# A change to a kernel

A Trainium2 kernel in Tile. Each change is traced through the code before it is run; then its result is given, and at the end why.

## The inputs

From the reference program:

~~~python
D_MODEL = 1024
BATCH = 1
SEQ = 512
DEPTH = 4
N_MIXERS = 3
CHUNK = 64
LN_EPS = 1e-5
RMS_EPS = 1e-6
L2_EPS = 1e-6
DN_ALPHA = (2 * DEPTH) ** 0.25
DN_BETA = (8 * DEPTH) ** -0.25
D_FF = ((8 * D_MODEL + 3 * 256 - 1) // (3 * 256)) * 256
GDN_DK = 128
GDN_DV = 128
GDN_HEADS = D_MODEL // GDN_DK
GDN_KEY = GDN_HEADS * GDN_DK
GDN_VAL = GDN_HEADS * GDN_DV
GDN_CONV = 4
GDN_QKV = 2 * GDN_KEY + GDN_VAL
GDN_IN = GDN_QKV + GDN_VAL + 2 * GDN_HEADS
HGRN_DK = 128
HGRN_HEADS = D_MODEL // HGRN_DK
HGRN_DV = D_MODEL // HGRN_HEADS
HGRN_IN = 4 * D_MODEL
GLA_HEADS = 4
GLA_KEY = D_MODEL // 2
GLA_DK = GLA_KEY // GLA_HEADS
GLA_VAL = D_MODEL
GLA_DV = GLA_VAL // GLA_HEADS
GLA_RANK = 16
GLA_TAU = 16.0
GLA_IN = 2 * GLA_KEY + 2 * GLA_VAL + GLA_RANK
N_GDN = (DEPTH + 2) // 3
N_HGRN = (DEPTH + 1) // 3
N_GLA = DEPTH // 3
kernel_name = "hybrid_gdn_hgrn2_gla_deepnorm"
F32 = jnp.float32
~~~

## The kernel

This version passes the check below. Parts that the changes do not touch are left out, as marked.

~~~python
from contextlib import ExitStack
from itertools import chain, repeat
import concourse.bass as bass
import concourse.tile as tile
from concourse import mybir
from concourse._compat import with_exitstack
F32 = mybir.dt.float32
F32R = mybir.dt.float32r
I32 = mybir.dt.int32
U8 = mybir.dt.uint8
AF = mybir.ActivationFunctionType
ALU = mybir.AluOpType
AX = mybir.AxisListType
PSUM = bass.MemoryType.PSUM
P = 128
T = 512
D = 1024
NT = T // P
KD = D // P
DEPTH = 4
DFF = 2816
NF = DFF // P
ALPHA = (2 * DEPTH) ** 0.25
LN_EPS = 1e-5
RMS_EPS = 1e-6
L2_EPS = 1e-6
H = 8
DK = 128
SCALE = DK ** -0.5
GLA_H = 4
GLA_TAU = 16.0
RSQRT_MAGIC = float(0x5F3759DF)
class Net:
    def __init__(self, ctx, tc, a, out):
        self.tc, self.nc, self.a, self.out = tc, tc.nc, a, out
        pool = lambda name, bufs, **kw: ctx.enter_context(tc.tile_pool(name=name, bufs=bufs, **kw))
        self.cp = pool("const", 1)
        self.raw = pool("raw", 2)
        self.wsp = pool("wsplit", 4)
        self.xp = pool("xT", 1)
        self.ar = pool("arena", 1)
        self.rawx = pool("rawx", 2)
        self.col = pool("cols", 2)
        self.mid = pool("mid", 1)
        self.dr = pool("dram", 2, space=bass.MemoryType.DRAM)
        self.acc = pool("acc", 4, space=PSUM)
        self.mx = pool("mx", 4, space=PSUM)
        self.n = 0
        self.deferred, self.late, self.lmask = [], [], None
        self.lo_eng = self.nc.vector
        self.xT = tuple(self.xp.tile([P, KD, T], F32R, name=n) for n in ("xTh", "xTl"))
        self.consts()
    def nm(self, s):
        self.n += 1
        return f"{s}_{self.n}"
    NRES = 8
    BUFS = {"st": 22, "sv": 5, "tr": 3, "on": 2, "vz": 6, "yy": 4}
    def t2(self, tag, shape=(P, 512), dt=F32, s="t"):
        return self.ar.tile(list(shape), dt, tag=tag, name=self.nm(s), bufs=self.BUFS[tag])
    def big(self, dt=F32):
        return self.ar.tile([P, 4, 512], dt, tag="nt", name=self.nm("nt"), bufs=2)
    def small(self, shape, dt=F32, tag=None, s="c", bufs=None):
        kw = {"bufs": bufs} if bufs else {}
        return self.col.tile(list(shape), dt, tag=tag or s, name=self.nm(s), **kw)
    def bank(self, pool, shape, s="ps"):
        return pool.tile(list(shape), F32, tag="b", name=self.nm(s))
    def consts(self):
        nc, cp = self.nc, self.cp
        V, G = nc.vector, nc.gpsimd
        c = lambda shape, dt, name: cp.tile(shape, dt, tag=name, name=name)
        self.ident = c([P, P], F32, "ident")
        G.memset(self.ident, 0.0)
        G.affine_select(out=self.ident, in_=self.ident, pattern=[[-1, P]], compare_op=ALU.not_equal,
                        fill=1.0, base=0, channel_multiplier=1)
        self.sel = c([40, H], F32R, "sel")
        V.tensor_tensor(self.sel, self.ident[:40, 0:H], self.ident[:40, 32:32 + H], ALU.add)
        self.ones = c([P, P], F32, "ones")
        G.memset(self.ones, 1.0)
        self.incl = c([P, P], F32, "incl")
        G.affine_select(out=self.incl, in_=self.ones, pattern=[[1, P]], compare_op=ALU.is_ge,
                        fill=0.0, base=0, channel_multiplier=-1)
        self.strict = c([P, P], F32, "strict")
        V.tensor_tensor(self.strict, self.incl, self.ident, ALU.subtract)
        pi = self.t2("sv", (P, 1), I32, s="pi")
        G.iota(pi, pattern=[[0, 1]], base=0, channel_multiplier=1)
        pm = c([P, 1], I32, "pm")
        V.tensor_scalar(pm, pi, 31, None, ALU.bitwise_and)
# ... lines 88 to 93 left out
        G.affine_select(out=self.eye16, in_=self.eye16, pattern=[[1, 16], [-1, 16]],
                        compare_op=ALU.not_equal, fill=1.0, base=0, channel_multiplier=0)
    def level_masks(self):
        V, G = self.nc.vector, self.nc.gpsimd
        xi, pi = (self.t2("sv", (P, P), I32, s="xp") for _ in range(2))
        G.iota(xi, pattern=[[1, P]], base=0, channel_multiplier=0)
        G.iota(pi, pattern=[[0, P]], base=0, channel_multiplier=1)
        V.tensor_tensor(xi, xi, pi, ALU.bitwise_xor)
        xf, tmp = (self.t2("sv", (P, P), s="mt") for _ in range(2))
        V.tensor_copy(xf, xi)
        self.lmask = {}
        for b in (1, 2, 4, 8):
            m = self.cp.tile([P, P // 2], U8, tag=f"lm{b}", name=f"lm{b}")
            V.tensor_scalar(tmp, xf, float(b), None, ALU.is_ge)
            V.tensor_tensor(tmp, tmp, self.strict, ALU.mult)
            odd = lambda t: t.rearrange("p (n e b) -> p n e b", e=2, b=b)[:, :, 1, :]
            V.scalar_tensor_tensor(m.rearrange("p (n b) -> p n b", b=b), odd(xf), float(2 * b), odd(tmp),
                                   ALU.is_lt, ALU.mult)
            self.lmask[b] = m
    def rsqrt(self, dst, x, n, key):
        V = self.nc.vector
        w = self.small([P, 3, n], F32, tag=f"rsq{key}", s="rsq")
        a, b, y = w[:, 0], w[:, 1], w[:, 2]
        V.tensor_scalar(y.bitcast(I32), x.bitcast(I32), -0.5, RSQRT_MAGIC, ALU.mult, ALU.add)
        for it in range(3):
            V.tensor_tensor(a, y, y, ALU.mult)
            V.scalar_tensor_tensor(b, a, -0.5, x, ALU.mult, ALU.mult)
            V.scalar_tensor_tensor(dst if it == 2 else y, b, 1.5, y, ALU.add, ALU.mult)
    def split_w(self, raw, shape, eng=None):
        nc = self.nc
        hi = self.wsp.tile(shape, F32R, tag="hi", name=self.nm("whi"))
        nc.scalar.copy(hi, raw)
        lo = self.wsp.tile(shape, F32R, tag="lo", name=self.nm("wlo"))
        (eng or nc.vector).tensor_tensor(lo, raw, hi.bitcast(F32), ALU.subtract)
        return hi, lo
    def load(self, view, shape):
        raw = self.raw.tile(shape, F32, tag="raw", name=self.nm("wraw"))
        self.nc.sync.dma_start(raw, view)
        return raw
    def funits(self, w, c0, n=2, eng=None):
        raw = self.load(w[:, c0:c0 + n * P].rearrange("(k p) c -> p k c", p=P), [P, KD, n * P])
        for j in range(n):
            yield self.split_w(raw[:, :, j * P:(j + 1) * P], [P, KD, P], eng)
    def narrow(self, view):
        nc = self.nc
        raw = self.mid.tile([P, KD, 16], F32, tag="rawb", name=self.nm("rawb"))
        nc.sync.dma_start(raw, view.rearrange("(k p) c -> p k c", p=P))
        wt = self.t2("sv", (P, KD, 48), F32R, s="wn")
        nc.gpsimd.memset(wt.bitcast(F32), 0.0)
        nc.vector.tensor_copy(wt[:, :, 0:16], raw)
        nc.vector.tensor_tensor(wt[:, :, 32:48], raw, wt[:, :, 0:16].bitcast(F32), ALU.subtract)
        return wt, None
    def proj2(self, w, c0):
        for wt in self.funits(w, c0):
            yield self.proj(wt)
    def mm3(self, out, a, b, start, stop):
        mm = self.nc.tensor.matmul
        (ah, al), (bh, bl) = a, b
        mm(out, ah, bl, start=start, stop=False)
        mm(out, ah, bh, start=False, stop=False)
        mm(out, al, bh, start=False, stop=stop)
    def proj(self, wt, m=P):
        ps = self.bank(self.acc, [P, T], "pj")
        self.proj_cols(ps, wt, slice(0, T), m)
        return ps
    def proj_cols(self, ps, wt, s, m=P):
        (wh, wl), (xh, xl) = wt, self.xT
        if wl is None:
            for k in range(KD):
                for x in (xl, xh):
                    self.nc.tensor.matmul(ps[:m, s], wh[:, k], x[:, k, s], start=k == 0 and x is xl,
                                          stop=k == KD - 1 and x is xh)
            return
        for k in range(KD):
            self.mm3(ps[:m, s], (wh[:, k], wl[:, k]), (xh[:, k, s], xl[:, k, s]), k == 0, k == KD - 1)
    def begin(self, wts):
        yield
        pss = [self.bank(self.acc, [P, T], "pj") for _ in wts]
        for i, (ps, (wt, m)) in enumerate(zip(pss, wts)):
            self.proj_cols(ps, wt, slice(0, 256), m)
            if i < 3:
                yield
        for ps, (wt, m) in zip(pss, wts):
            self.proj_cols(ps, wt, slice(256, 512), m)
        return pss
    def put_xT(self, i, src, e, gb=None):
        nc = self.nc
        xh, xl = self.xT
        ps = self.bank(self.mx, [P, 4, P], "xtp")
        for k in range(4):
            nc.tensor.transpose(ps[:, k], src[:, k * P:(k + 1) * P], self.ident)
        dst = (slice(None), slice(4 * e, 4 * e + 4), slice(i * P, (i + 1) * P))
# ... lines 186 to 197 left out
    def get_x(self):
        x = []
        for i in range(NT):
            x.append([self.t2("st", s="x") for _ in range(2)])
            for e in range(2):
                self.nc.sync.dma_start(x[i][e], self.x_dram[i * P:(i + 1) * P, e * 512:(e + 1) * 512])
        return x
    def early(self, unit):
        while self.late:
            self.late.pop(0)()
        return unit()
    def load_x(self):
        self.x_dram = self.a["x"][0]
        x = []
        def load(i):
            x.append([self.t2("st", s="x") for _ in range(2)])
            for e in range(2):
                self.nc.sync.dma_start(x[i][e], self.x_dram[i * P:(i + 1) * P, e * 512:(e + 1) * 512])
        def tr(i):
            for e in range(2):
                self.put_xT(i, x[i][e], e)
        load(0), load(1)
        with self.tc.manual_schedule(engines={mybir.EngineType.PE, mybir.EngineType.Activation}):
# ... lines 221 to 229 left out
            next(self.nxt)
    def split_w1(self, raw, dst):
        nc = self.nc
        hi, lo = dst
        nc.scalar.copy(hi, raw)
        nc.vector.tensor_tensor(lo, raw, hi.bitcast(F32), ALU.subtract)
        return hi, lo
# ... lines 237 to 254 left out
    def mm_tok(self, ps, i, kt, wt, start, stop):
        s = slice(i * P, (i + 1) * P)
        self.mm3(ps, (kt[0][:, s], kt[1][:, s]), wt, start, stop)
    def vblock(self, w, c0, dst):
        ps = [self.bank(self.acc, [P, 512], "vp") for _ in range(NT)]
        xh, xl = self.xT
        for k, wt in self.kblocks(w[:, c0:c0 + 512], 0, 0, KD):
            for i in range(NT):
                self.mm_tok(ps[i], i, (xh[:, k], xl[:, k]), wt, k == 0, k == KD - 1)
            if k == KD - 1:
                for i in range(NT):
                    self.nc.scalar.copy(dst[:, i], ps[i])
            if k % 2:
                yield
    def down_part(self, kt, w, k0, dh, pool, alpha):
        ps = [self.bank(pool, [P, 512], "dn") for _ in range(NT)]
        k1 = k0 + len(kt)
        for k, wt in self.kblocks(w, dh, k0, k1):
            for i in range(NT):
                self.mm_tok(ps[i], i, kt[k - k0], wt, k == k0, k == k1 - 1)
        for i in range(NT):
            self.add_x(ps[i], i, dh, alpha)
    def add_x(self, ps, i, dh, alpha):
        s = self.x[i][dh]
        self.nc.vector.scalar_tensor_tensor(s, s, alpha, ps, ALU.mult, ALU.add)
        return s
    def down_norm(self, kt, w, k0, pools, alpha, g, b, to_dram, to_out, rtags):
        nc, V = self.nc, self.nc.vector
        n = len(kt)
        lnw = []
        for v in (g, b):
            for e in range(2):
                t = self.t2("vz", s="lnw")
                nc.gpsimd.dma_start(t, v[e * 512:(e + 1) * 512].partition_broadcast(P))
                lnw.append(t)
        if not to_out:
            gb = self.columns(self.rows([v.rearrange("(k p) -> k p", p=P) for v in (g, b)]), "lngb")
        stats = self.small([P, NT, 2, 6], s="bnst")
        self.down_part(kt, w, k0, 0, pools[0], alpha)
        for i in range(NT):
            V.bn_stats(stats[:, i, 0], self.x[i][0])
        ps = [self.bank(pools[1], [P, 512], "dn") for _ in range(NT)]
        kr = n - self.NRES
        for k, wt in self.kblocks(w, 1, k0, k0 + kr):
            for i in range(NT):
                self.mm_tok(ps[i], i, kt[k - k0], wt, k == k0, False)
        res = list(self.kblocks(w, 1, k0 + kr, k0 + n, rtags))
        next(self.nxt)
        if to_dram:
            self.x_dram = self.dr.tile([T, D], F32, tag="xd", name=self.nm("xd"))
        def norm(i):
            V.bn_stats(stats[:, i, 1], self.add_x(ps[i], i, 1, alpha))
            c = self.small([P, 5], s="lnc", bufs=4)
            V.bn_aggr(c[:, 0:2], stats[:, i])
            V.tensor_scalar(c[:, 2:3], c[:, 1:2], LN_EPS, None, ALU.add)
            self.rsqrt(c[:, 3:4], c[:, 2:3], 1, "ln")
            V.scalar_tensor_tensor(c[:, 4:5], c[:, 0:1], -1.0, c[:, 3:4], ALU.mult, ALU.mult)
            for e in range(2):
                r = self.x[i][e]
                if i == NT - 1 and e == 0:
                    V.tensor_scalar(r, r, c[:, 0:1], c[:, 3:4], ALU.subtract, ALU.mult)
                else:
                    nc.scalar.activation(r, r, AF.Identity, bias=c[:, 4:5], scale=c[:, 3:4])
        def affine(i):
            last = to_out and i == NT - 1
            for e in range(2):
                r = self.x[i][e]
                if last:
                    for c, eng in (((slice(0, 512), V),) if e == 0 else ((slice(0, 256), V), (slice(256, 512), nc.gpsimd))):
                        eng.tensor_tensor(r[:, c], r[:, c], lnw[e][:, c], ALU.mult)
                        eng.tensor_tensor(r[:, c], r[:, c], lnw[2 + e][:, c], ALU.add)
                else:
                    (V if to_out and i < 2 else nc.gpsimd).tensor_tensor(r, r, lnw[e], ALU.mult)
                    nc.gpsimd.tensor_tensor(r, r, lnw[2 + e], ALU.add)
                if to_out or to_dram:
                    dst = self.out[0] if to_out else self.x_dram
                    nc.sync.dma_start(dst[i * P:(i + 1) * P, e * 512:(e + 1) * 512], r)
        def down(i, k1, k2):
            for k, wt in res[k1:k2]:
                self.mm_tok(ps[i], i, kt[k - k0], wt, k == k0, k == k0 + n - 1)
        def tr(i):
            for e in range(2):
                self.put_xT(i, self.x[i][e], e, gb)
        with self.tc.manual_schedule(engines={mybir.EngineType.PE}):
            for i in range(NT):
                cut = 0 if to_out or i < 2 else i - 1
                down(i, 0, cut)
                if cut:
                    tr(i - 2)
                down(i, cut, None)
                norm(i)
            if not to_out:
                next(self.nxt)
                tr(2)
                next(self.nxt)
                tr(3)
                next(self.nxt)
        for i in range(NT):
            affine(i)
    def ffn(self, layer, last):
        nc, a = self.nc, self.a
        w_in, w_dn = a["ffn_w_in"][layer], a["ffn_w_down"][layer]
        kt = []
        gu, uu = (self.funits(w_in, c0, eng=self.lo_eng) for c0 in (0, DFF))
        pss = yield from self.begin([(next(gu), P), (next(gu), P), (next(uu), P)])
        pss.append(self.proj(next(uu)))
        def up(f0, f1, pss=None):
            for f in range(f0, f1, 2):
                big = self.big(F32R) if f - f0 < 4 else None
                if pss is None or f > f0:
                    pss = [*self.proj2(w_in, f * P), *self.proj2(w_in, DFF + f * P)]
                for j in range(2):
                    s = self.t2("tr", s="sg")
                    nc.scalar.activation(s, pss[j], AF.Silu)
                    nc.vector.tensor_tensor(s, s, pss[2 + j], ALU.mult)
                    kt.append(self.split_t(s, "vz" if f + j == 11 else "st", big and (big[:, 2 * j], big[:, 2 * j + 1])))
        up(0, 12, pss)
        for dh in range(2):
            self.down_part(kt[:12], w_dn, 0, dh, self.mx, ALPHA)
        up(12, NF)
        self.down_norm(kt[12:], w_dn, 12, (self.mx, self.mx), 1.0, a["ffn_ln_g"][layer], a["ffn_ln_b"][layer],
                       not last, last, ("yy", "sv"))
    def out_proj(self, ys, w, layer):
        def parts():
            for h, y in enumerate(chain(ys, self.flush())):
                hi, lo = self.xT[0][:, h], self.xT[1][:, h]
                self.nc.scalar.copy(hi, y)
                self.nc.vector.tensor_tensor(lo, y, hi.bitcast(F32), ALU.subtract)
                yield hi, lo
        self.x = self.get_x()
        self.down_norm(Lazy(parts(), KD), w, 0, (self.acc, self.mx), ALPHA, self.a["mix_ln_g"][layer],
                       self.a["mix_ln_b"][layer], False, False, ("nt", "sv"))
    def split_t(self, s, tag, dst):
        hi, lo = dst or (self.t2(tag, dt=F32R, s="hhi"), self.t2(tag, dt=F32R, s="hlo"))
        self.nc.scalar.copy(hi, s)
        self.nc.vector.tensor_tensor(lo, s, hi.bitcast(F32), ALU.subtract)
        return hi, lo
    def rows(self, views):
        n = sum(v.shape[0] for v in views)
        st = self.mid.tile([n, P], F32, tag="stage", name=self.nm("stage"))
        r = 0
        for v in views:
            self.nc.gpsimd.dma_start(st[r:r + v.shape[0], :], v)
            r += v.shape[0]
        return st
    def columns(self, st, tag):
        n = st.shape[0]
        ps = self.bank(self.mx, [P, n], "stp")
        self.nc.tensor.transpose(ps, st, self.ident[:n, :n])
        t = self.mid.tile([P, n], F32, tag=tag, name=self.nm(tag))
        self.nc.vector.tensor_copy(t, ps)
        return t
    def tok(self, src, dst=None):
        ps = self.bank(self.mx, [P, NT, P], "tp")
        for i in range(NT):
            self.nc.tensor.transpose(ps[:, i], src[:, i * P:(i + 1) * P], self.ident)
        if dst is not None:
            self.nc.scalar.copy(dst, ps)
        return ps
    def head_stats(self, on, ss, i):
        junk = self.small([P, P], s="junk", bufs=2)
        self.nc.scalar.activation(junk, on, AF.Square, accum_out=ss[:, i:i + 1])
    def finish(self, heads, ss, dv, nw, tag, facs=None):
        nc, V, G = self.nc, self.nc.vector, self.nc.gpsimd
# ... lines 419 to 423 left out
        else:
            V.tensor_scalar(c[:, 0], ss, SCALE * SCALE / dv, RMS_EPS, ALU.mult, ALU.add)
        self.rsqrt(c[:, 1], c[:, 0], n * NT, "o")
        if facs is not None:
            V.scalar_tensor_tensor(c[:, 1], c[:, 1], SCALE, facs[0], ALU.mult, ALU.mult)
        else:
            V.tensor_scalar(c[:, 1], c[:, 1], SCALE, None, ALU.mult)
        todo = [(on, k, e) for k, (ons, gates) in enumerate(heads) for e, on in enumerate(ons)]
        for (on, k, e), eng in zip(todo, (V, G)):
            eng.tensor_tensor(on, on, c[:, 1, k * NT:(k + 1) * NT, None].broadcast_to([P, NT, P]), ALU.mult)
        self.deferred += [(on, nw[e], heads[k][1][e], tag) for on, k, e in todo]
    def flush(self):
        todo, self.deferred = self.deferred, []
        for on, nw, gate, tag in todo:
            pt = self.bank(self.mx, [P, T], "ytp")
            for i in range(NT):
                self.nc.tensor.transpose(pt[:, i * P:(i + 1) * P], on[:, i], self.ident)
            y = self.t2(tag, s="y")
            gate = gate[0][gate[1]]
            self.nc.vector.scalar_tensor_tensor(y, pt, nw, gate, ALU.mult, ALU.mult)
            yield y
    def gdn(self, layer, j):
        nc, a = self.nc, self.a
        V, S, G, mm = nc.vector, nc.scalar, nc.gpsimd, nc.tensor.matmul
        w = a["gdn_w_in"][j]
        wn = self.narrow(w[:, 4096:4112])
        cw = self.rows([a["gdn_conv_w"][j].rearrange("t (f p) -> (t f) p", p=P), a["gdn_norm_w"][j:j + 1, :]])
        par = self.mid.tile([P, 2, H], F32, tag="par", name=self.nm("par"))
        nc.gpsimd.dma_start(par[:, 0], a["gdn_a_log"][j].partition_broadcast(P))
        nc.gpsimd.dma_start(par[:, 1], a["gdn_dt_bias"][j].partition_broadcast(P))
        qu, ku = (self.funits(w, c0, eng=self.lo_eng) for c0 in (0, 1024))
        pb, *pre = yield from self.begin([(wn, 48), (next(qu), P), (next(qu), P), self.early(lambda: (next(ku), P))])
        pre = [pre[:2], (p for p in [pre[2], None])]
        with self.tc.high_priority():
            ba = self.t2("tr", s="ba")
            ba_copy = S.copy(ba[:48], pb[:48])
            pb = self.bank(self.mx, [P, NT, 48], "bat")
            for i in range(NT):
                nc.tensor.transpose(pb[:, i], ba[:48, i * P:(i + 1) * P], self.ident[:48, :48])
            pt = self.small([P, NT, 16], s="bat", bufs=1)
            V.tensor_copy(pt, pb[:, :, 32:48])
            V.tensor_tensor(pt, pt, pb[:, :, 0:16], ALU.add)
            cw = self.columns(cw, "cw")
            HC = H * NT
            names = ["beta", "y", "n", "e", "s", "s2", "p", "G", "Gl", "dl", "gam", "b2", "irk", "fac"]
            cols = self.mid.tile([P, len(names), HC], F32, tag="gcols", name=self.nm("gcols"))
            C = {nme: cols[:, k] for k, nme in enumerate(names)}
            C |= {"eG": C["s"], "neG": C["s2"], "fac2": C["p"]}
            hv = lambda t: t.rearrange("p (h c) -> p h c", c=NT)
            S.activation(hv(C["beta"]), pt[:, :, 0:8].rearrange("p c h -> p h c"), AF.Exp, scale=-1.0)
            V.tensor_scalar(C["beta"], C["beta"], 1.0, None, ALU.add)
            V.reciprocal(C["beta"], C["beta"])
            bc = lambda t: t[:, :, None].broadcast_to([P, H, NT])
            y, n, e, s, s2, p = (C[k] for k in ("y", "n", "e", "s", "s2", "p"))
            V.tensor_tensor(hv(y), pt[:, :, 8:16].rearrange("p c h -> p h c"), bc(par[:, 1]), ALU.add)
            V.scalar_tensor_tensor(n, y, -1.0, y, ALU.mult, ALU.min)
            S.activation(e, n, AF.Exp)
            with self.tc.issue_after(ba_copy.ins):
                S.activation(par[:, 0], par[:, 0], AF.Exp)
            V.tensor_scalar(s2, e, 2.0, None, ALU.add)
            V.reciprocal(s, s2)
            V.tensor_tensor(s, s, e, ALU.mult)
            V.tensor_tensor(s2, s, s, ALU.mult)
            V.tensor_scalar(p, s2, 1.0 / 15.0, None, ALU.mult)
            for k in (13, 11, 9, 7, 5, 3):
                V.scalar_tensor_tensor(p, p, 1.0 / k, s2, ALU.add, ALU.mult)
            V.scalar_tensor_tensor(p, p, 1.0, s, ALU.add, ALU.mult)
            V.tensor_scalar(n, y, 0.0, None, ALU.max)
            V.scalar_tensor_tensor(n, p, 2.0, n, ALU.mult, ALU.add)
            V.scalar_tensor_tensor(hv(e), hv(n), -1.0, bc(par[:, 0]), ALU.mult, ALU.mult)
            pg = self.bank(self.mx, [P, 2, HC], "pg")
            mm(pg[:, 0], self.incl, e, start=True, stop=True)
            mm(pg[:, 1], self.ones, e, start=True, stop=True)
            V.tensor_copy(cols[:, 7:9], pg)
            V.tensor_tensor(C["dl"], C["Gl"], C["G"], ALU.subtract)
            S.activation(C["dl"], C["dl"], AF.Exp)
            S.activation(C["gam"], C["Gl"], AF.Exp)
            S.activation(C["eG"], C["G"], AF.Exp)
            V.tensor_scalar(C["neG"], C["eG"], -1.0, None, ALU.mult)
            pr = self.bank(self.mx, [H, T], "prow")
            for i in range(NT):
                nc.tensor.transpose(pr[:, i * P:(i + 1) * P], hv(C["G"])[:, :, i], self.ident)
            gr = self.mid.tile([40, T], F32R, tag="grh", name=self.nm("gr"))
            G.memset(gr.bitcast(F32), 0.0)
            S.copy(gr[:H], pr)
            V.tensor_tensor(gr[32:32 + H], pr, gr[:H].bitcast(F32), ALU.subtract)
        def conv(ps, tile_no, dst):
            raw = self.rawx.tile([P, T + 3], F32, tag="rawx", name=self.nm("rawx"))
            G.memset(raw[:, 0:3], 0.0)
            S.copy(raw[:, 3:], ps)
            wc = lambda t: cw[:, t * 24 + tile_no:t * 24 + tile_no + 1]
            S.activation(dst, ps, AF.Copy, scale=wc(3))
            silus()
            for t in (2, 1, 0):
                V.scalar_tensor_tensor(dst, raw[:, t:t + T], wc(t), dst, ALU.mult, ALU.add)
            pending.append(dst)
        def silus():
            while pending:
                t = pending.pop()
                S.activation(t, t, AF.Silu)
        pending = []
        ys = []
        NB, NPAR = 4, 2
        def decays(b):
            nt4, dms = self.big().rearrange("p h (c t) -> p h c t", t=P), []
            for lh in range(NB):
                h = b * NB + lh
                gb = self.bank(self.mx, [P, T], "gb")
                mm(gb, self.sel[:, h:h + 1].broadcast_to([40, P]), gr, start=True, stop=True)
                dm = self.t2("st", (P, NT, P), s="dm")
                for i in range(NT):
                    V.tensor_scalar(dm[:, i], gb[:, i * P:(i + 1) * P], hv(C["G"])[:, h, i:i + 1], 0.0,
                                    ALU.subtract, ALU.min)
                S.activation(dm, dm, AF.Exp)
                G.tensor_tensor(nt4[:, lh], dm, self.strict[:, None, :].broadcast_to([P, NT, P]), ALU.mult)
                G.tensor_tensor(dm, dm, self.incl[:, None, :].broadcast_to([P, NT, P]), ALU.mult)
                dms.append(dm)
            return nt4, dms
        ahead = decays(0)
        for b in range(H // NB):
            nt4, dms = ahead
            ss = self.small([P, 2, NB * NT], s="ssqk")
            nb2 = self.small([P, NB * NT], s="nb2")
            st = {}
            for h0 in range(b * NB, b * NB + NB, 2):
                qs, ks = [], []
                for n, (lst, c0, t0) in enumerate(((qs, 0, 0), (ks, 1024, 8))):
                    for e, ps in enumerate(pre[n] if h0 == 0 else self.proj2(w, c0 + h0 * P)):
                        if ps is None:
                            ps = self.proj(next(ku))
                        lst.append(self.t2("st", s="qk"))
                        conv(ps, t0 + h0 + e, lst[-1])
                silus()
                if h0 == NB:
                    ys += self.flush()
                for h in (h0, h0 + 1):
                    q, k = qs[h - h0], ks[h - h0]
                    lh = h - b * NB
                    nt, dm = nt4[:, lh], dms[lh]
                    for src, dst in ((k, nt), (q, dm)):
                        pk = self.bank(self.mx, [P, NT, P], "kk")
                        for i in range(NT):
                            sl = slice(i * P, (i + 1) * P)
                            mm(pk[:, i], k[:, sl], src[:, sl], start=True, stop=True)
                        V.tensor_tensor(dst, pk, dst, ALU.mult)
                    kd = self.t2("st", (P, NT, P), s="kd")
                    for n_src, src in enumerate((k, q)):
                        ptk = self.tok(src)
                        if src is k:
                            V.tensor_tensor(kd, ptk, hv(C["dl"])[:, h, :, None].broadcast_to([P, NT, P]), ALU.mult)
                        for i in range(NT):
                            junk = self.small([P, P], s="junk", bufs=2)
                            S.activation(junk, ptk[:, i], AF.Square,
                                                 accum_out=ss[:, n_src, lh * NT + i:lh * NT + i + 1])
                    st[h] = (k, q, dm, kd)
                bs = slice(h0 * NT, (h0 + 2) * NT)
                ls = slice((h0 - b * NB) * NT, (h0 - b * NB + 2) * NT)
                se = self.small([P, 2, 2 * NT], s="sse")
                rs = self.small([P, 2, 2 * NT], s="rsk")
                V.tensor_scalar(se, ss[:, :, ls], L2_EPS, None, ALU.add)
                self.rsqrt(rs.rearrange("p a b -> p (a b)"), se.rearrange("p a b -> p (a b)"), 4 * NT, "qk")
                V.tensor_tensor(C["b2"][:, bs], rs[:, 0], rs[:, 0], ALU.mult)
                V.tensor_tensor(C["b2"][:, bs], C["b2"][:, bs], C["beta"][:, bs], ALU.mult)
                V.tensor_scalar(nb2[:, ls], C["b2"][:, bs], -1.0, None, ALU.mult)
                for e, eng in enumerate((G, V)):
                    lh = h0 - b * NB + e
                    eng.tensor_tensor(nt4[:, lh], nt4[:, lh],
                                      nb2[:, lh * NT:(lh + 1) * NT, None].broadcast_to([P, NT, P]), ALU.mult)
                V.tensor_copy(C["fac"][:, bs], rs[:, 1])
                V.tensor_tensor(C["fac2"][:, bs], rs[:, 1], rs[:, 1], ALU.mult)
                V.tensor_tensor(C["irk"][:, bs], se[:, 0], rs[:, 0], ALU.mult)
            vz = {}
            def values():
                for h0 in range(b * NB, b * NB + NB, 2):
                    for e, ps in enumerate(self.proj2(w, 2048 + h0 * P)):
                        vf = self.t2("tr", s="vf")
                        conv(ps, 16 + h0 + e, vf)
# ... lines 601 to 604 left out
                        G.tensor_tensor(vk, vk, C["irk"][:, hi, None].broadcast_to([P, NT, P]), ALU.mult)
# ... lines 606 to 618 left out
            def steps(h):
                k, q, am, kd = st[h]
                vk, zg = vz[h]
                U = nt4[:, h - b * NB]
# ... lines 623 to 644 left out
                            V.scalar_tensor_tensor(s_new, st_s, cc("gam", i), w3[:, 2], ALU.mult, ALU.add)
# ... lines 646 to 659 left out
            for g in range(b * NB, b * NB + NB, NPAR):
# ... lines 661 to 665 left out
                self.finish(fin, oss.rearrange("p h i -> p (h i)"), DK, [cw[:, 96:97]], "yy",
                            (C["fac"][:, hsl], C["fac2"][:, hsl]))
                if g == b * NB:
                    ys += self.flush()
        self.out_proj(ys, a["gdn_w_out"][j], layer)
    def solve(self, nt):
        nc = self.nc
        V, S, G, mm = nc.vector, nc.scalar, nc.gpsimd, nc.tensor.matmul
        hc = nt.shape[1]
        sv = lambda shape, s: self.t2("sv", shape, s=s)
        quads = [slice(32 * q, 32 * q + 32) for q in range(4)]
        half = [slice(32 * q, 32 * q + 16) for q in range(4)]
        u = self.small([P, 272], tag="u16", s="u16")
        U = u[:, :256].rearrange("p (i k) -> p i k", k=16)
        G.tensor_copy(U, self.eye16)
        xt = sv((P, 16, 2, 16), "xt")
        for r in quads:
            V.transpose(xt[r].rearrange("p c e s -> p c (e s)"),
                        nt[r, :, r].rearrange("p h (e c) -> p c e h", e=2))
        m = self.small([P, 272], tag="u16", s="m16")
        M = m[:, :256].rearrange("p (i k) -> p i k", k=16)
        V.tensor_scalar(M, xt[:, :, 0], self.hi16[:, 0:1], None, ALU.mult)
# ... lines 688 to 690 left out
        for c in range(1, 8):
            pr = self.small([P, 2, 7, 7], tag="prd", s="prd", bufs=2)
            V.tensor_tensor(pr[:, :, :c, :c], u8[:, :, :c, :c], m8[:, :, c:c + 1, :c].broadcast_to([P, 2, c, c]), ALU.mult)
            V.tensor_reduce(u8[:, :, :c, c], pr[:, :, :c, :c], AX.X, ALU.add)
        pr = sv((P, 8, 8, 8), "pr8")
        z = self.small([P, 8, 8], s="z8", bufs=1)
        V.tensor_tensor(pr, U[:, 0:8, None, 0:8].broadcast_to([P, 8, 8, 8]),
                        M[:, None, 8:16, 0:8].broadcast_to([P, 8, 8, 8]), ALU.mult)
        V.tensor_reduce(z, pr, AX.X, ALU.add)
        V.tensor_tensor(pr, z[:, :, None, :].broadcast_to([P, 8, 8, 8]),
                        U[:, 8:16, 8:16].rearrange("p c j -> p j c")[:, None].broadcast_to([P, 8, 8, 8]), ALU.mult)
        V.tensor_reduce(U[:, 0:8, 8:16], pr, AX.X, ALU.add)
        td, ud = sv((P, hc, 32), "td"), sv((P, hc, 32), "ud")
        for dst, src in ((td, U), (ud, U.rearrange("p s c -> p c s"))):
            V.transpose(dst.rearrange("p h (e c) -> p c e h", e=2), src[:, :, None, :].broadcast_to([P, 16, 2, 16]))
        yield 3
        py = self.bank(self.mx, [P, 2, hc, 16], "iy")
        V.memset(py, 0.0)
        pu = py[:, 1]
        for i in range(hc):
            for q, r in enumerate(half):
                mm(py[r, 0, i], nt[r, i, 32 * q + 16:32 * q + 32], td[r, i, 0:16], start=True, stop=True)
        yt = sv((P, hc, 16), "yt")
        S.copy(yt, py[:, 0])
        yield 1
        for i in range(hc):
            for r in half:
                mm(pu[r, i], yt[r, i], ud[r, i, 16:32], start=True, stop=True)
        V.scalar_tensor_tensor(ud[:, :, 16:32], ud[:, :, 16:32], self.hi16[:, 1:2], pu, ALU.mult, ALU.add)
        V.tensor_scalar(ud[:, :, 0:16], ud[:, :, 0:16], self.hi16[:, 0:1], None, ALU.mult)
        V.transpose(td, ud)
        yield 1
        y2 = sv((P, hc, 32), "y2")
        pu = self.bank(self.mx, [P, hc, 32], "iu")
        py = self.bank(self.mx, [P, hc, 32], "iy")
        for q in (0, 2):
            r1, r2 = quads[q], quads[q + 1]
            for i in range(hc):
                mm(py[r2, i], nt[r1, i, r2], td[r1, i], start=True, stop=True)
            S.copy(y2[r2], py[r2])
        for r in quads:
            G.tensor_copy(nt[r, :, r], ud[r])
        hh = hc // 2
        t64 = [sv((64, hh, 64), "t64") for _ in range(2)]
        for g in range(2):
            G.memset(t64[g][0:32, :, 32:64], 0.0)
            for r in quads[:2]:
                S.copy(t64[g][r, :, r], td[r, g * hh:(g + 1) * hh])
        yield 1
        for q in (0, 2):
            r1, r2 = quads[q], quads[q + 1]
            for i in range(hc):
                mm(pu[r1, i], y2[r2, i], ud[r2, i], start=True, stop=True)
            if q == 0:
                for g in range(2):
                    V.transpose(t64[g][32:64, :, 0:32], pu[r1, g * hh:(g + 1) * hh])
            V.tensor_copy(nt[r1, :, r2], pu[r1])
        yield 1
        lo, up = slice(0, 64), slice(64, P)
        for g in range(2):
            y3 = sv((P, hh, 64), "y3")
# ... lines 752 to 763 left out
        V, S, G, mm = nc.vector, nc.scalar, nc.gpsimd, nc.tensor.matmul
        am = self.t2("st", (P, NT, P), s="am")
        ps = self.bank(self.mx, [P, NT, P], "sd")
# ... lines 767 to 809 left out
    def decay_chains(self, heads):
        V, mm = self.nc.vector, self.nc.tensor.matmul
# ... lines 812 to 819 left out
        for i in range(NT):
            for e, (q, am, pt, kt, v) in enumerate(heads):
                mm(ob[e][:, i], am[:, i], v[:, i], start=True, stop=i == 0)
                if i > 0:
                    sn = self.small([P, P], s="Sst", bufs=5)
                    if i == 1:
                        V.tensor_copy(sn, su[e][:, 0])
                    else:
                        V.scalar_tensor_tensor(sn, st[e], pt[:, i - 1:i], su[e][:, i - 1], ALU.mult, ALU.add)
                    st[e] = sn
                    mm(ob[e][:, i], q[:, i * P:(i + 1) * P], sn, start=False, stop=True)
                self.nc.scalar.copy(ons[e][:, i], ob[e][:, i])
                self.head_stats(ons[e][:, i], ss[:, e], i)
        return ons, ss
    def hgrn(self, layer, j):
        nc, a = self.nc, self.a
        V, S = nc.vector, nc.scalar
# ... lines 837 to 840 left out
        c = self.mid.tile([P, 4, H], F32, tag="par", name=self.nm("lbc"))
        mxv, sm, lb, oml = (c[:, k] for k in range(4))
        V.tensor_tensor(mxv, lg[:, 0], lg[:, 1], ALU.max)
        for l in range(2, DEPTH):
            V.tensor_tensor(mxv, mxv, lg[:, l], ALU.max)
        V.tensor_tensor(lg, lg, mxv[:, None, :].broadcast_to([P, DEPTH, H]), ALU.subtract)
        S.activation(lg, lg, AF.Exp)
        V.tensor_tensor(sm, lg[:, 0], lg[:, 1], ALU.add)
        for l in range(2, DEPTH):
            V.tensor_tensor(sm, sm, lg[:, l], ALU.add)
        V.reciprocal(mxv, sm)
        V.tensor_tensor(lg, lg, mxv[:, None, :].broadcast_to([P, DEPTH, H]), ALU.mult)
        V.tensor_copy(lb, lg[:, 0])
        for l in range(1, layer + 1):
            V.tensor_tensor(lb, lb, lg[:, l], ALU.add)
        V.tensor_tensor(lb, lb, lg[:, 0], ALU.subtract)
        V.tensor_scalar(oml, lb, -1.0, 1.0, ALU.mult, ALU.add)
        if self.lmask is None:
            self.level_masks()
        fu, qu = (self.funits(w, c0, eng=self.lo_eng) for c0 in (1024, 0))
        pre = yield from self.begin([(next(fu), P), (next(fu), P), (next(qu), P)])
        ys = []
        for h0 in range(0, H, 2):
            hd = [[], []]
            for e, pf in enumerate(pre[:2] if h0 == 0 else self.proj2(w, 1024 + h0 * P)):
                h = h0 + e
                f, k = self.t2("sv", s="f"), self.t2("st", s="k")
                S.activation(f, pf, AF.Sigmoid)
                S.activation(k, pf, AF.Sigmoid, scale=-1.0)
                V.tensor_scalar(f, f, oml[:, h:h + 1], lb[:, h:h + 1], ALU.mult, ALU.add)
                V.tensor_scalar(k, k, oml[:, h:h + 1], None, ALU.mult)
                hd[e] += [f, k]
            for e, pq in enumerate((p or self.proj(next(qu)) for p in (pre[2], None)) if h0 == 0
                                   else self.proj2(w, h0 * P)):
                q = self.t2("st", s="q")
                S.activation(q, pq, AF.Sigmoid)
                V.tensor_tensor(q, q, pq, ALU.mult)
                hd[e].append(q)
            def heads():
                gens = [self.decay_head(hd[e][2], hd[e][1], hd[e][0], res[e]) for e in range(2)]
                while gens:
                    gens = [g for g in gens if next(g, 0) is None]
                    yield
            def gates():
                for g0 in (h0 - 2, h0):
                    for pr in self.proj2(w, 3072 + g0 * P):
                        zg = self.t2("vz", s="zg")
                        S.activation(zg, pr, AF.Sigmoid)
                        V.tensor_tensor(zg, zg, pr, ALU.mult)
                        zgs.append(zg)
                        yield
                    if g0 < h0:
                        ys.extend(self.flush())
            res = [[], []]
            if h0 % 4 == 0:
                ys += self.flush()
                vb, zgs = self.big(), []
            weave(heads(), gates() if h0 % 4 else self.vblock(w, 2048 + h0 * P, vb), 2)
            vks = [vb[:, :, (h % 4) * P:(h % 4 + 1) * P] for h in (h0, h0 + 1)]
            ons, ss = self.decay_chains([(hd[e][2], *res[e], vks[e]) for e in range(2)])
            self.finish([([on], [(zgs, (h0 + e) % 4)]) for e, on in enumerate(ons)], ss.rearrange("p h i -> p (h i)"), P,
                        [cw[:, 32:33]], "st")
        self.out_proj(ys, a["hgrn_w_out"][j], layer)
    def gla(self, layer, j):
        nc, a = self.nc, self.a
        V, S, G, mm = nc.vector, nc.scalar, nc.gpsimd, nc.tensor.matmul
        w = a["gla_w_in"][j]
        cw = self.columns(self.rows([a["gla_b_gk"][j].rearrange("(h p) -> h p", p=P),
                                     a["gla_norm_w"][j].rearrange("(e p) -> e p", p=P)]), "cw")
        wn = self.narrow(w[:, 3072:3088])
        w2 = self.mid.tile([48, 512], F32, tag="grh", name=self.nm("w2"))
        G.memset(w2, 0.0)
        for r in (0, 32):
            nc.gpsimd.dma_start(w2[r:r + 16], a["gla_w_gk2"][j])
        if self.lmask is None:
            self.level_masks()
        ku, qu = (self.funits(w, c0, eng=self.lo_eng) for c0 in (512, 0))
        pb, *pre = yield from self.begin([(wn, 48), (next(ku), P), (next(ku), P), (next(qu), P)])
        pre = {512: pre[:2], 0: (p or self.proj(next(qu)) for p in (pre[2], None))}
# ... lines 920 to 922 left out
        for h0 in range(0, GLA_H, 2):
# ... lines 924 to 945 left out
                def gates():
                    for g0 in (h0, h0 + 1):
                        for pr in self.proj2(w, 2048 + 2 * g0 * P):
                            zg = self.t2("vz", s="zg")
                            S.activation(zg, pr, AF.Silu)
                            zgs.append(zg)
                            yield
                        if g0 == h0:
                            ys.extend(self.flush())
# ... lines 955 to 963 left out
class Lazy(list):
    def __init__(self, items, n):
        self.items, self.n = items, n
    def __len__(self):
        return self.n
    def __getitem__(self, i):
        while list.__len__(self) <= i:
            self.append(next(self.items))
        return list.__getitem__(self, i)
def weave(main, fill, every):
    n = 0
    for _ in main:
        n += 1
        if n % every == 0:
            next(fill, None)
    for _ in fill:
        pass
INPUTS = ["x", "gdn_w_in", "gdn_conv_w", "gdn_a_log", "gdn_dt_bias", "gdn_norm_w", "gdn_w_out",
# ... lines 982 to 999 left out
def kernel(**inputs):
# ... lines 1001 to 1005 left out
    for name in INPUTS:
        v = np.ascontiguousarray(inputs[name])
        arrays[f"in_{name}"] = v
        aps[name] = nc.dram_tensor(f"in_{name}", v.shape, mybir.dt.from_np(v.dtype), kind="ExternalInput").ap()
    out = nc.dram_tensor("out_0", (1, T, D), F32, kind="ExternalOutput").ap()
# ... lines 1011 to 1015 left out
~~~

## The check

Each version is built for the chip and then run in the instruction-level simulator with its race detector on. The run must end, and the outputs must be finite and agree with the reference within bounds. A version can fail by a data race, a semaphore race, a deadlock, NaN or inf, wrong values, a read of memory that it has not written, or a refusal by the build. The simulator fills memory that was never written with NaN and refuses most reads of bytes that still belong to an earlier tile. Tile gives a tile its slot at its first write; tiles of one tag take their slots in the order in which the code first writes them, while other ready work may be reordered; a deadlock over slots is found when the kernel is built. The race detector takes semaphore waits and drains, with what follows from them, as order. Queue order serves between TensorE's matmuls and transposes, except in the row-tile case below; on another engine it does not order a compute instruction's write after an earlier compute instruction's read, whatever the distance. It also counts as data races, when nothing orders them, two engines on one PSUM bank and 32-partition quadrant, reads included; two matmuls from different row tiles of one tiling mode into one bank and quadrant; and two Pool instructions in which different Q7 cores both read or both write the same 16 partitions, the cores being counted from each operand's start partition. A wait on an engine's compute instruction covers its earlier compute instructions. Most reads of SBUF or PSUM bytes last written under another tensor's name are refused, padding included.

## Change 1, to the kernel above

~~~diff
--- before.py
+++ after.py
@@ -465,7 +465,7 @@
             V.tensor_tensor(pt, pt, pb[:, :, 0:16], ALU.add)
             cw = self.columns(cw, "cw")
             HC = H * NT
-            names = ["beta", "y", "n", "e", "s", "s2", "p", "G", "Gl", "dl", "gam", "b2", "irk", "fac"]
+            names = ["beta", "y", "n", "e", "s", "s2", "p", "G", "Gl", "dl", "gam", "b2", "irk", "fac", "nG"]
             cols = self.mid.tile([P, len(names), HC], F32, tag="gcols", name=self.nm("gcols"))
             C = {nme: cols[:, k] for k, nme in enumerate(names)}
             C |= {"eG": C["s"], "neG": C["s2"], "fac2": C["p"]}
@@ -495,6 +495,7 @@
             mm(pg[:, 0], self.incl, e, start=True, stop=True)
             mm(pg[:, 1], self.ones, e, start=True, stop=True)
             V.tensor_copy(cols[:, 7:9], pg)
+            V.tensor_scalar(C["nG"], C["G"], -1.0, None, ALU.mult)
             V.tensor_tensor(C["dl"], C["Gl"], C["G"], ALU.subtract)
             S.activation(C["dl"], C["dl"], AF.Exp)
             S.activation(C["gam"], C["Gl"], AF.Exp)
@@ -508,14 +509,12 @@
             S.copy(gr[:H], pr)
             V.tensor_tensor(gr[32:32 + H], pr, gr[:H].bitcast(F32), ALU.subtract)
         def conv(ps, tile_no, dst):
-            raw = self.rawx.tile([P, T + 3], F32, tag="rawx", name=self.nm("rawx"))
-            G.memset(raw[:, 0:3], 0.0)
-            S.copy(raw[:, 3:], ps)
             wc = lambda t: cw[:, t * 24 + tile_no:t * 24 + tile_no + 1]
             S.activation(dst, ps, AF.Copy, scale=wc(3))
             silus()
             for t in (2, 1, 0):
-                V.scalar_tensor_tensor(dst, raw[:, t:t + T], wc(t), dst, ALU.mult, ALU.add)
+                n = T - 3 + t
+                V.scalar_tensor_tensor(dst[:, T - n:], ps[:, :n], wc(t), dst[:, T - n:], ALU.mult, ALU.add)
             pending.append(dst)
         def silus():
             while pending:
@@ -532,11 +531,10 @@
                 mm(gb, self.sel[:, h:h + 1].broadcast_to([40, P]), gr, start=True, stop=True)
                 dm = self.t2("st", (P, NT, P), s="dm")
                 for i in range(NT):
-                    V.tensor_scalar(dm[:, i], gb[:, i * P:(i + 1) * P], hv(C["G"])[:, h, i:i + 1], 0.0,
-                                    ALU.subtract, ALU.min)
-                S.activation(dm, dm, AF.Exp)
-                G.tensor_tensor(nt4[:, lh], dm, self.strict[:, None, :].broadcast_to([P, NT, P]), ALU.mult)
-                G.tensor_tensor(dm, dm, self.incl[:, None, :].broadcast_to([P, NT, P]), ALU.mult)
+                    S.activation(dm[:, i], gb[:, i * P:(i + 1) * P], AF.Exp, bias=hv(C["nG"])[:, h, i:i + 1])
+                for dst, base in ((nt4[:, lh], -1), (dm, 0)):
+                    G.affine_select(out=dst, in_=dm, pattern=[[0, NT], [1, P]], compare_op=ALU.is_ge, fill=0.0,
+                                    base=base, channel_multiplier=-1)
                 dms.append(dm)
             return nt4, dms
         ahead = decays(0)
~~~

### Trace

1. The hunks in order.
- Hunk 1: `names` gains "nG"; `cols` (pool `mid`, tag "gcols") grows from [128, 14, 32] to [128, 15, 32] fp32.
- Hunk 2: a new VectorE `tensor_scalar` writes `C["nG"] = -G`.
- Hunk 3: `conv` loses `raw` (tag "rawx"), its GpSimd memset and the ScalarE copy; the three taps read the PSUM bank `ps` (pool `acc`, tag "b") directly and update `dst[:, T-n:]`.
- Hunk 4: `decays` replaces the VectorE subtract-and-min, the Exp and two GpSimd multiplies by four ScalarE Exp reads of `gb` (pool `mx`) with a pointer bias, and two `affine_select` calls.

2. Hunk 1. "nG" is appended at index 14, so `cols[:, 7:9]` still names "G" and "Gl", and the aliases "eG", "neG", "fac2" keep their columns. Growth is 32 × 4 = 128 bytes per partition, while `rawx` no longer holds 2 × 515 × 4 = 4120 bytes. Space shrinks on balance.

3. Hunk 2. Is G written before the read? `V.tensor_copy(cols[:, 7:9], pg)` stands directly above, on the same tile, and Tile tracks that read-after-write. All 32 columns of "nG" are written here, before `ahead = decays(0)` first reads them. The name is also distinct from "neG", which holds -exp(G).

4. Hunk 3, indices. Before: `raw[:, 3+m] = ps[:, m]`, so tap t adds `wc(t) * ps[j+t-3]` to `dst[j]`, with zeros for j < 3-t. After: t=2 gives n=511, `dst[:, 1:] += wc(2) * ps[:, :511]`, so `dst[j]` takes `ps[j-1]`. t=1 gives n=510 and `ps[j-2]`; t=0 gives n=509 and `ps[j-3]`. These match j+t-3. The skipped columns received zero before. `S.activation(dst, ps, AF.Copy, scale=wc(3))` writes all 512 columns first, so no tap reads unwritten bytes.

5. Hunk 3, operands. Each tap has one PSUM tensor input (`ps`), one SBUF tensor input (`dst`) and an SBUF pointer scalar. The Trainium skill, "PSUM — Partial Sum Buffer", allows VectorE at most one tensor input from PSUM; this has one. All start at partition 0, offsets are multiples of 4 bytes, and input and output slices of `dst` coincide exactly.

6. Hunk 3, bank conflict. ScalarE and VectorE now both read `ps`. Can the reads overlap? The first tap reads and writes `dst`, which the ScalarE Copy wrote, so it waits on that instruction, the only ScalarE read of `ps`. The later taps chain through `dst`. TensorE's next write into the slot waits for the release of `ps`, which depends on all accessors, now including the taps. For `pre`, the four banks from `begin` are complete (both column halves) before any read. This suspicion closes on the `dst` dependency.

7. Hunk 3, slots. `ps` now lives until the third tap. The taps need `dst` (tag "st" or "tr") and `cw`. The Copy into `dst` already held `ps` until `dst` had a slot, so no new slot wait enters; the taps need only VectorE. The removed waits (rawx slot reuse, memset before taps) guarded only `raw`. No cycle appears in the printed lines.

8. Hunk 4, what is computed. `gr` holds the transposed G as high part (rows 0 to 7) and low part (rows 32 to 39); `sel[:, h]` picks rows h and 32+h, so `gb[p, t] = G[t]` of head h on every partition. G is `incl.T @ e`, a running sum within a 128-token chunk of `e = -softplus(y) * exp(a_log)`, which is never positive. So `gb[p, i*128+f] - G[p]` is at most 0 for f ≥ p and at least 0 for f < p. The old line clamped with `0.0, ALU.subtract, ALU.min` before Exp. The new line feeds the unclamped difference to Exp.

9. How large does the argument get? At p=127, f=0 it is the sum of |e| over tokens 1 to 127. fp32 exp overflows above about 88.7, which needs a mean |e| of 88.7/127 ≈ 0.70 per token in any one of 8 heads × 4 chunks × 2 GDN layers. `setup_inputs` is not printed, so `a_log` and `dt_bias` are unknown. With both near 0 and a unit-scale projection, softplus averages about 0.8 and the sum is near 100, over the limit. With exp(a_log) spread up to 16 and softplus near 0.05 to 0.1, a single head at 10 × 0.08 = 0.8 crosses it too. With uniformly small decay it stays finite. Overflow in some head is the likelier case: `dm` then holds +inf in the corner f ≪ p right after the Exp.

10. Does the inf travel on? `affine_select` evaluates `base + f - p` (step 0 over the chunk axis, step 1 over f, `channel_multiplier=-1`). With base -1 it keeps f - p - 1 ≥ 0, that is f > p, equal to `strict`. With base 0 it keeps f ≥ p, equal to `incl`, built by the same form in `consts`. Elsewhere it writes the fill 0.0 by selection, not by multiplication, so inf × 0 never forms. Every overflowing element has f < p and is replaced in both outputs. The only readers of the unmasked `dm` are these two selects. The inf is therefore confined to the Exp output and the select input, but it does exist on the way, and the check names that as a failure. Whether the simulator stops at a non-finite intermediate, the Trainium skill does not say.

11. Kept values. For f ≥ p the argument is `fma(gb, 1, -G)`. On the diagonal the high and low split leaves at most a residue of rounding size, so exp would exceed 1 by about 1e-5 at most, which lies within rounding. The order of the loop matters: `nt4[:, lh]` is taken from `dm` first, then `dm` is masked in place; either order would give the same strict result.

12. Hunk 4, races and operands. `gb` is now read only by ScalarE after the matmul. The bias is an SBUF [128, 1] fp32 column at index h*4+i, e.g. h=0, i=0 → 0; h=7, i=3 → 31. The selects use SBUF only, as GpSimd requires. Both Pool instructions start every operand at partition 0, so each Q7 core touches its own 16 partitions in both. The write of `dm` after its read by the first select is the same pair as before and is tracked on the tile. `nt4[:, lh]` is fully written, [128, 4, 128], under its own name.

13. Slot order in `decays`. The first write of `dm` moves from VectorE to ScalarE; program order among "st" tiles is unchanged. The second call of `decays` lies in left-out lines (values, steps), and nothing is assumed about it.

14. Weighing. Indices, masks, bank ordering and slots all close. The one open item is the dropped clamp: step 9 makes an inf in `dm` likely for these inputs on every schedule, and step 10 shows it is selected away before any arithmetic, so final outputs would be finite and right if the run tolerates it. The forecast turns on input size and on the intermediate being counted. Since inf on the way counts as failure, the forecast is an inf at `S.activation(dm[:, i], gb[...], AF.Exp, bias=...)`, with a pass as the close alternative.

Verdict before the run: it produces NaN or inf (chance of passing: 42 in 100).

### Result

The version produced NaN or inf.

~~~text
NonfiniteError: dt.float32@gb_213_1520_set:[[512, 128], [1, 128]]_acted has 1268 nonfinite elements, 7.7392578125%
~~~

## Trying a fix

Step 9 found it: the `_acted` tensor is the Exp of a 128 by 128 slice of `gb_213`. Of 16384 elements, 1268 overflowed (7.739%), within the 8128 having f < p. The repair must bound those elements before Exp; masking there also spares VectorE.

~~~diff
--- before.py
+++ after.py
@@ -532,8 +532,10 @@
                 dm = self.t2("st", (P, NT, P), s="dm")
                 for i in range(NT):
-                    S.activation(dm[:, i], gb[:, i * P:(i + 1) * P], AF.Exp, bias=hv(C["nG"])[:, h, i:i + 1])
-                for dst, base in ((nt4[:, lh], -1), (dm, 0)):
-                    G.affine_select(out=dst, in_=dm, pattern=[[0, NT], [1, P]], compare_op=ALU.is_ge, fill=0.0,
-                                    base=base, channel_multiplier=-1)
+                    S.activation(dm[:, i], gb[:, i * P:(i + 1) * P], AF.Identity, bias=hv(C["nG"])[:, h, i:i + 1])
+                G.affine_select(out=dm, in_=dm, pattern=[[0, NT], [1, P]], compare_op=ALU.is_ge, fill=-200.0,
+                                base=0, channel_multiplier=-1)
+                S.activation(dm, dm, AF.Exp)
+                G.affine_select(out=nt4[:, lh], in_=dm, pattern=[[0, NT], [1, P]], compare_op=ALU.is_ge, fill=0.0,
+                                base=-1, channel_multiplier=-1)
                 dms.append(dm)
             return nt4, dms
~~~

Identity gives the finite difference, the first select replaces every f < p by -200, and Exp of that underflows to 0 in fp32, so `dm` is finite and masked. The second select makes the strict copy. No tile or slot is added, and `gb` is still read by ScalarE alone. The risk left is a fault in the PSUM taps of `conv` that this stop hid; steps 4 to 7 leave none visible, so a pass is likely. Chance of passing: 86 in 100.

The patched version passed the check.

The run confirms that the masked difference reaches Exp finite and that outputs agree; it was not on a chip. The patch cures the overflow and keeps `nG` and the direct `gb` reads. It gives up Exp fused into the PSUM read: the select to `nt4` now waits for a select and an Exp on `dm`. The PSUM taps of `conv` passed only together with the rest. The printed lines show no other place to mend.

## Why change 1 failed

The deciding rule comes from the message: the simulator stops at an activation whose result is non-finite, even where `affine_select` would discard the values next. Before the change, `0.0, ALU.subtract, ALU.min` held the argument of Exp at or below zero.

By the code, every overflowing element has f < p, and both selects put `fill=0.0` there before any arithmetic. The failing version's outputs would therefore likely be finite, but that was not run on a chip.

The trace in hindsight. Steps 8 to 10 decided it. Step 9 rested on guessed sizes of `a_log` and `dt_bias`, since `setup_inputs` is not printed; the result confirms overflow. It also settles step 10's doubt: the simulator stops at the non-finite intermediate. Step 11 is false in "The order of the loop matters": masking to f ≥ p and then to f > p equals masking to f > p, so either order gives the same `nt4`, as the end of that sentence admits. Its "about 1e-5" was a guess. Step 13 left the second `decays` call unexamined, since it lies in left-out lines. Step 14's finite, right outputs for the unclamped form were not reached by any run. The patched version's pass agrees with steps 4 to 7 on `conv`. No second fault appeared.

To carry over. When a change folds a subtraction into the bias of Exp and masks afterwards, check the sign and size of the argument over the masked-out elements too. A clamp removed ahead of Exp can let a cumulative log-decay difference pass about 88.7; where it does, the simulator stops at that activation even if a select would discard the values.
